# A change to a kernel

A Trainium2 kernel in raw Bass. Each change is traced through the code before it is run; then its result is given, and at the end why.

## The inputs

From the reference program:

~~~python
D_MODEL = 1024
BATCH = 1
SEQ = 256
DEPTH = 2
GRID_W = 64
CTX_LEN = 256
HEAD_DIM = 64
ATTN_SCALE = HEAD_DIM ** -0.5
NA_HEADS = 8
NA_WIDTH = NA_HEADS * HEAD_DIM
WIN_ROWS = 8
WIN_COLS = 16
QCOL_BLK = 16
KCOL_BAND = QCOL_BLK + WIN_COLS
POOL_WINDOWS = (2, 4, 8, 16)
POOL_GROUPS = 4
POOL_GW = 128
POOL_WIDTH = POOL_GROUPS * POOL_GW
SWA_HEADS = 8
SWA_KV_HEADS = 2
SWA_GROUP = SWA_HEADS // SWA_KV_HEADS
SWA_WIDTH = SWA_HEADS * HEAD_DIM
SWA_KV_WIDTH = SWA_KV_HEADS * HEAD_DIM
SWA_WINDOW = 128
SWA_BLK = 128
ROPE_THETA = 10000.0
ROPE_AXIS_DIM = HEAD_DIM // 2
N_BRANCHES = 3
BRANCH_W = 512
IN_DIM = 3 * NA_WIDTH + POOL_WIDTH + SWA_WIDTH + 2 * SWA_KV_WIDTH + N_BRANCHES * D_MODEL
N_GROUPS = 4
EXP_PER_GROUP = 8
N_EXPERTS = N_GROUPS * EXP_PER_GROUP
TOP_K = 2
D_EXPERT = 512
MOE_BLK = 128
N_MOD = 6
NORM_EPS = 1e-6
NEG_INF = -1e30
kernel_name = 'hybrid_natten_pool_swa_hmoe_dit'
_drawn_inputs = setup_inputs
def setup_inputs(seed: int = 0) -> dict:
    key = jax.random.key(seed)
    ks = jax.random.split(key, 23)
    f32 = jnp.float32
    def nrm(k, shape, std):
        return jax.random.normal(k, shape, f32) * std
    D = D_MODEL
    return {
        'x': nrm(ks[0], (BATCH, SEQ, D), 1.0),
        'c': nrm(ks[1], (BATCH, D), 1.0),
        'ctx': nrm(ks[2], (BATCH, CTX_LEN, D), 1.0),
        'c_ctx': nrm(ks[3], (D,), 1.0),
        'w_mod': nrm(ks[4], (DEPTH, D, N_MOD * D), D ** -0.5),
        'b_mod': nrm(ks[5], (DEPTH, N_MOD * D), 0.02),
        'norm1_g': 1.0 + nrm(ks[6], (DEPTH, D), 0.02),
        'norm2_g': 1.0 + nrm(ks[7], (DEPTH, D), 0.02),
        'w_in': nrm(ks[8], (DEPTH, D, IN_DIM), D ** -0.5),
        'rpb_a': nrm(ks[9], (DEPTH, NA_HEADS, 2 * WIN_ROWS - 1, 2 * WIN_COLS - 1), 0.5),
        'w_pool': nrm(ks[10], (DEPTH, POOL_GROUPS, POOL_GW, POOL_GW), POOL_GW ** -0.5),
        'pool_scale': 1.0 + nrm(ks[11], (DEPTH, POOL_WIDTH), 0.1),
        'sink_c': nrm(ks[12], (DEPTH, SWA_HEADS), 1.0),
        'w_branch': nrm(ks[13], (DEPTH, N_BRANCHES, BRANCH_W, D), BRANCH_W ** -0.5),
        'w_out': nrm(ks[14], (DEPTH, D, D), D ** -0.5),
        'w_router_group': nrm(ks[15], (DEPTH, D, N_GROUPS), D ** -0.5),
        'b_router_group': nrm(ks[16], (DEPTH, N_GROUPS), 0.01),
        'w_router_expert': nrm(ks[17], (DEPTH, D, N_EXPERTS), D ** -0.5),
        'b_router_expert': nrm(ks[18], (DEPTH, N_EXPERTS), 0.01),
        'w_exp_gate': nrm(ks[19], (DEPTH, N_EXPERTS, D, D_EXPERT), D ** -0.5),
        'w_exp_up': nrm(ks[20], (DEPTH, N_EXPERTS, D, D_EXPERT), D ** -0.5),
        'w_exp_down': nrm(ks[21], (DEPTH, N_EXPERTS, D_EXPERT, D), D_EXPERT ** -0.5),
        'final_g': 1.0 + nrm(ks[22], (D,), 0.02),
    }
def setup_inputs(seed=0):
    import zlib
    import numpy as np
    out = dict(_drawn_inputs(seed))
    spreads = {}
    factors = {'sink_c': 8.0, 'b_router_expert': 4.341, 'final_g': 8.031, 'b_router_group': 2.904}
    for name, (base, spread) in spreads.items():
        noise = np.random.default_rng([zlib.crc32(name.encode()), seed]).standard_normal(out[name].shape)
        drawn = base * np.exp(spread * noise) if base else spread * noise
        out[name] = jnp.asarray(drawn.astype(out[name].dtype))
    for name, factor in factors.items():
        out[name] = (out[name] * factor).astype(out[name].dtype)
    return out
~~~

## The kernel

This version passes the check below. Parts that the changes do not touch are left out, as marked.

~~~python
from contextlib import ExitStack
import concourse.bass as bass
from concourse import mybir
F32 = mybir.dt.float32
F32R = mybir.dt.float32r
BF16 = mybir.dt.bfloat16
I32 = mybir.dt.int32
U32 = mybir.dt.uint32
ALU = mybir.AluOpType
ACT = mybir.ActivationFunctionType
AX = mybir.AxisListType.X
P = 128
D = 1024
KC = D // P
SEQ = 256
NTOK = 2 * SEQ
DEPTH = 2
HD = 64
SBUF_TOP = 229344
HEADS = 8
ROWS, GW = 4, 64
SCALE = HD ** -0.5
IN_TILES = 5888 // P
COLS = {"aq": 0, "ak": 4, "av": 8, "u": 12, "cq": 16, "ck": 20, "cv": 21, "g": 22}
N_MOD = 6
MB = 384
MOD_BLOCKS, MBC = N_MOD * D // MB, MB // P
FIRST_MODS = -(-2 * D // MB)
WEIGHT_SLOTS = 6
DMA_SCRATCH = 4096
EPS = 1e-6
NEG = -1e30
RPB_REPEATS = GW + 1
NG, EPG = 4, 8
NE = NG * EPG
FE = 512
BLK = 64
HALF = BLK // 2
MORE = 32
AHEAD = 3
LATENT, CONTEXT = slice(0, SEQ), slice(SEQ, NTOK)
CONST_COLS = {"ident": 128, "rot": 128, "mean": 128, "cos": 256, "sin": 256, "colok": 64, "colneg": 64,
# ... lines 43 to 47 left out
NCONST = _at
class Signal:
    def __init__(self, sem, counts):
        self.sem, self.counts, self.n, self.seen = sem, counts, 0, {}
    def tick(self, *step, by=1):
        self.n += by
        self.seen[step] = self.n
        return by
    def at(self, *step):
        return self.counts[step] if self.counts else 1
def mixer_jobs(l):
    both = l == 0
# ... lines 60 to 100 left out
def hybrid_block(nc, t, out, counts=None):
    signals = {}
    y_rows = nc.dram_tensor("y_rows", (3 * NTOK + BLK, D), F32).ap()
    ctx = ExitStack()
    with ctx:
        def sb(name, shape, dt=F32):
            return ctx.enter_context(nc.sbuf_tensor(name, shape, dt))
        def signal(name):
            s = Signal(ctx.enter_context(nc.semaphore(name)), counts and counts[name])
            signals[name] = s
            return s
        def placed(name, shape, at, dt=F32):
            return nc.alloc_sbuf_tensor_at(name, shape, dt, offset=at)
        MOE_AT = SBUF_TOP - 96 * 1024
        ARENA_AT = MOE_AT - 46 * 1024
        HT_AT = ARENA_AT - 4 * KC * NTOK
        WS_AT = HT_AT - WEIGHT_SLOTS * 4 * D
        xt = sb("xt", [P, KC, NTOK])
        ht = placed("ht", [P, KC, NTOK], HT_AT)
        arena = placed("arena", [P, 46 * 256], ARENA_AT)
        moe = placed("moe", [P, 96 * 256], MOE_AT)
        ws = placed("ws", [P, WEIGHT_SLOTS, 8, P], WS_AT)
        aux = sb("aux", [P, 4, 512])
        mrow = sb("mrow", [P, 512])
        ident, rot, mean_w = sb("ident", [P, P]), sb("rot", [P, P]), sb("mean_w", [P, P])
        cos, sin = sb("cos", [P, SEQ]), sb("sin", [P, SEQ])
        colok, colneg = sb("colok", [P, GW]), sb("colneg", [P, GW])
        edge = sb("edge", [P, 4, 16])
        small = sb("small", [P, 32])
        tri_b, ones_b = sb("tri_b", [P, P], BF16), sb("ones_b", [P, P], BF16)
        cond = sb("cond", [P, KC, 32])
        colv = sb("colv", [P, 144])
        modv = sb("modv", [P, DEPTH, 2, N_MOD * KC])
        gain = sb("gain", [P, 2, 2, KC])
        half_gate = sb("half_gate", [P, 2, KC])
        sink, minus_sink = sb("sink", [P, DEPTH, HEADS]), sb("minus_sink", [P, DEPTH, HEADS])
        wr = sb("wr", [P, KC, NG + NE])
        br = sb("br", [P, NG + NE])
        stat = sb("stat", [P, 2, 16])
        eps = sb("eps", [P, 1])
        route_w = sb("route_w", [P, 2, 4])
        dest = sb("dest", [P, 2, 4], U32)
        slots1 = sb("slots1", [P, NTOK])
        n_of = sb("n_of", [1, NE], I32)
        start_of = sb("start_of", [1, NE], I32)
        ps = ctx.enter_context(nc.psum_tensor("ps", [P, 8, 512], F32))
        def part(base, kib, size, *dims, dt=F32):
            v = base[:, int(kib * 256):int((kib + size) * 256)]
            if dt is not F32:
                v = v.bitcast(dt)
            if len(dims) == 2:
                v = v.rearrange("p (a b) -> p a b", b=dims[1])
            if len(dims) == 3:
                v = v.rearrange("p (a b c) -> p a b c", b=dims[1], c=dims[2])
            return v
# ... lines 156 to 170 left out
        ysb = [part(arena, 40 + 2 * i, 2) for i in range(3)]
        sq_tile = [part(arena, 32 + 4 * i, 4, KC, P) for i in range(2)]
        yg = [[part(arena, 16 + 8 * i + 4 * k, 4) for k in range(2)] for i in range(2)]
        act_g = [aux[:, i, 0:256] for i in range(3)]
# ... lines 175 to 197 left out
        ck_raw, rt0, rt1 = prob[0][:, 0, :], prob[0][:, 1, 0:SEQ], prob[0][:, 1, SEQ:]
        sq, rs = [aux[:, i, :] for i in range(3)], aux[:, 3, :]
        swa = aux[:, 3, :].rearrange("p (q k) -> p q k", q=2)
        aux_flat = aux[:, :, :].rearrange("p a b -> p (a b)")
        pad = [aux_flat[:, i * 544:(i + 1) * 544].rearrange("p (s n) -> p s n", s=2) for i in range(2)]
        bias = [aux[:, i, :].rearrange("p (q r k) -> p q r k", q=2, r=ROWS) for i in range(4)]
        tile_bank, score_bank = [ps[:, i, :] for i in range(2)], ps[:, 2:4, :]
        prob_bank = ps[:, 4:6, :].rearrange("p b (k q) -> p (b k) q", q=SEQ)
        pv_bank, misc = ps[:, 6, :], ps[:, 7, :]
# ... lines 207 to 227 left out
        def mod_place(i):
            return i if i < FIRST_MODS else i % 2
        def width(l):
            return NTOK if l == 0 else SEQ
        def streams(l):
            return [(0, LATENT), (1, CONTEXT)] if l == 0 else [(0, LATENT)]
        def kt_of(kind, h):
            return (ck[HD * (h % 2):HD * (h % 2) + HD, h // 4, :] if kind == "c"
                    else ak[HD * (h % 2):HD * (h % 2) + HD, h // 2, :])
        def q_of(kind):
            return cq if kind == "c" else aq
        def v_of(kind, h, tile):
            return (cv[:, tile, HD * (h // 4):HD * (h // 4) + HD] if kind == "c"
                    else av[:, tile, HD * h:HD * h + HD])
# ... lines 242 to 265 left out
        def plan_banks():
            order = [("in", c) for c in range(KC)]
            for l in range(DEPTH):
                for j in mixer_jobs(l):
                    if j[0] == "tile":
                        order.append((l,) + j[1:])
                    if j[0] == "pool":
                        order += [(l, "pool", gr) for gr in range(4)]
                order += [(l, "g2", n) for n in range(KC)] + [(l, "wo", n) for n in range(KC)]
            return {step: i % 2 for i, step in enumerate(order)}
# ... lines 276 to 285 left out
        def high_part(i):
            return w_first if i in firsts else w_hi[:, i % 2]
        def ws_release(l, job):
            if job[0] == "tile":
                return g["tile_done"], (l, job[1], job[2])
            if job[0] == "pool":
                return g["pool_done"], (l, 3)
            if job[0] == "g2":
                return g["gate_done"], (l, job[1])
            if job[0] == "wb" and job[1] == 0 and l == 0:
                return g["branches_ab"], (l, job[2])
            if job[0] == "wb":
                return g["branch_done"], (l, job[2])
            return g["out_done"], (l, job[1])
        block = ctx.enter_context(nc.Block())
        @block.sync
        def _(sp):
            def const(name, dst):
                a, b = CONST_AT[name]
                sp.dma_start(dst, t["consts"][:, a:b]).then_inc(g["consts_in"].sem, g["consts_in"].tick(name, by=16))
# ... lines 306 to 313 left out
            a, b = CONST_AT["mean"]
            sp.dma_start(mean_w[:, :], t["consts"][:, a:b]).then_inc(g["mean_in"].sem, g["mean_in"].tick(by=16))
            sp.dma_start(vec_rows[0:96, 0, :], t["b_mod"].rearrange("l (a p) -> (l a) p", p=P)) \
                .then_inc(g["vecs_in"].sem, g["vecs_in"].tick(0, by=16))
# ... lines 318 to 325 left out
            def load_mod(l, n):
                i = len(mods)
                mods.append((l, n))
                if i >= FIRST_MODS:
                    last = i - FIRST_MODS if i < FIRST_MODS + 2 else i - 2
                    sp.wait_ge(g["modp_done"].sem, g["modp_done"].at(*mods[last]))
                at = mod_place(i)
                sp.dma_start(mw[at], t["w_mod"][l, n]).then_inc(mw_in[at].sem, mw_in[at].tick(l, n, by=16))
            def load_expert(e_src, slot, pieces=range(6)):
                for i in pieces:
                    if i < 4:
                        ks = slice(2 * i, 2 * i + 2)
                        sp.dma_start(wgu[slot][:, ks], e_src(t["w_exp_gate_up"])[:, ks]) \
                            .then_inc(gu_in[slot].sem, 16)
                    else:
                        ks = slice(2 * (i - 4), 2 * (i - 4) + 2)
                        sp.dma_start(wd[slot][:, ks, :], e_src(t["w_exp_down"])[:, ks, :]) \
                            .then_inc(wd_in[slot].sem, 16)
            held = []
            def load_weight(l, src, m, job):
                slot = len(held) % WEIGHT_SLOTS
                if len(held) >= WEIGHT_SLOTS:
                    last, step = held[-WEIGHT_SLOTS]
                    sp.wait_ge(last.sem, last.at(*step))
                sp.dma_start(ws[:, slot, 0:m, :], src).then_inc(ws_in[slot].sem, ws_in[slot].tick(l, job, by=16))
                held.append(ws_release(l, job))
# ... lines 352 to 372 left out
                        def source(w):
                            return w[l, bass.ds(2 * i + slot, 1)].rearrange("a p k n -> (a p) k n")
# ... lines 375 to 378 left out
            sp.wait_ge(g["fin_copied"].sem, g["fin_copied"].at(1))
            sp.wait_ge(g["prep"].sem, g["prep"].at("fin", 1))
            sp.dma_start(out[0].rearrange("(t p) d -> p t d", p=P), hr[:, 0:2, :]) \
                .then_inc(g["out_saved"].sem, g["out_saved"].tick(0, by=16))
            sp.wait_ge(g["out_saved"].sem, 16)
        @block.tensor
        def _(pe):
            free = {}
            def claim(bank):
                if bank in free:
                    s, step = free.pop(bank)
                    pe.wait_ge(s.sem, s.at(*step))
            def next_tile_bank(*step):
                claim(tile_banks[step])
                return tile_banks[step]
            def product(l, job, bank, cols, hi, lo, ready=None, rows=range(KC), hi_at=0):
                slot, w = ws_slots[(l, job)], w_hi[:, split_at[(l, job)] % 2]
                pe.wait_ge(g["w_lo_set"].sem, g["w_lo_set"].at(l, job))
                for i, k in enumerate(rows):
                    if ready:
                        pe.wait_ge(g[ready].sem, g[ready].at(l, k))
                    a_hi, a_lo = hi[:, hi_at + i, 0:cols], lo[:, i, 0:cols]
                    pe.matmul(ps[:, bank, 0:cols], w[:, k, :], a_hi, start=(i == 0), stop=False)
                    pe.matmul(ps[:, bank, 0:cols], w[:, k, :], a_lo, start=False, stop=False)
                    mm = pe.matmul(ps[:, bank, 0:cols], w_lo[:, slot, k, :], a_hi, start=False, stop=(k == rows[-1]))
                return mm
# ... lines 405 to 417 left out
            def weights(l, job):
                slot = ws_slots[(l, job)]
                pe.wait_ge(ws_in[slot].sem, ws_in[slot].at(l, job))
                return ws[:, slot]
# ... lines 422 to 440 left out
            def modp(l, n):
                i = n_mod[0]
                n_mod[0] += 1
                bank, at = (2 + i % 2 if i < FIRST_MODS else 7), mod_place(i)
                claim(bank)
                pe.wait_ge(mw_in[at].sem, mw_in[at].at(l, n))
                for k in range(KC):
                    q = k % 4
                    mm = pe.matmul(ps[32 * q:32 * q + 32, bank, 0:MB], cond[:, k, :], mw[at][:, k, :], start=(k < 4), stop=(k >= 4))
                mm.then_inc(g["modp_done"].sem, g["modp_done"].tick(l, n))
                free[bank] = (g["modp_copied"], (l, n))
            def modt(l, n):
                first = l == 0 and n < FIRST_MODS
                bank, rows = (4 + n % 2, mrows[n % 2]) if first else (7, mrow)
                if first:
                    pe.wait_ge(g["modp_copied"].sem, g["modp_copied"].at(l, n))
                claim(bank)
                for q in range(MBC):
                    mm = pe.transpose(ps[:, bank, q * P:(q + 1) * P], rows[:, q * P:(q + 1) * P], ident[:, :])
                mm.then_inc(g["modt_done"].sem, g["modt_done"].tick(l, n))
                free[bank] = (g["mod_summed"], (l, n))
            def mean(l, which, c):
                w = width(l) if which != "n1" else NTOK
                if c == 0:
                    claim(6)
                pe.wait_ge(g["sq_done"].sem, g["sq_done"].at(l, which, c))
                pe.matmul(pv_bank[:, 0:w], mean_w[:, :], sq[c % 3][:, 0:w], start=(c == 0), stop=(c == KC - 1)) \
                    .then_inc(g["mean_done"].sem, g["mean_done"].tick(l, which, c))
                if c == KC - 1:
                    free[6] = (g["rstd_sqrt"], (l, which))
# ... lines 471 to 480 left out
            for l in range(DEPTH):
# ... lines 482 to 620 left out
                for k in range(KC):
                    pe.wait_ge(g["norm_add"].sem, g["norm_add"].at(l, "n2", k))
                    mm = pe.matmul(ps[0:NG + NE, 6, 0:w_all], wr[:, k, :], ht[:, k, 0:w_all], start=(k == 0), stop=(k == KC - 1))
                mm.then_inc(g["logits_t"].sem, g["logits_t"].tick(l))
# ... lines 625 to 649 left out
                def pick_x(picks, tiles):
                    for tile in tiles:
                        for j in range(2):
                            mm = pe.matmul(ps[BLK * j:BLK * j + BLK, 0, :], picks[:, tile, :], hr[:, tile, 512 * j:512 * j + 512],
                                           start=(tile == 0), stop=(tile == nt - 1))
                    if tile == nt - 1:
                        mm.then_inc(g["xs_done"].sem, 1)
                def turn_x():
                    for c in range(4):
                        mm = pe.transpose(ps[:, 7, c * P:(c + 1) * P], xs[:, c * P:(c + 1) * P], ident[:, :])
                    mm.then_inc(g["xt_done"].sem, 1)
                def gate_up(bank, x, w):
                    for k in range(KC):
                        for j in range(2):
                            at = P * (k % 4) + BLK * (k // 4)
                            mm = pe.matmul(ps[BLK * j:BLK * j + BLK, bank, :].rearrange("p (g n) -> p g n", g=2), x[:, at:at + BLK],
                                           w[:, k, 512 * j:512 * j + 512].rearrange("p (g n) -> p g n", g=2), start=(k == 0), stop=(k == KC - 1))
                    mm.then_inc(g["gu_done"].sem, 1)
                def turn_h(src):
                    for c in range(2):
                        mm = pe.transpose(ps[:, 1, c * P:(c + 1) * P], src[:, c * P:(c + 1) * P], ident[:, :])
                    mm.then_inc(g["hidt_done"].sem, 1)
                def down(bank, src, w, sem):
                    for k in range(4):
                        for j in range(2):
                            mm = pe.matmul(ps[BLK * j:BLK * j + BLK, bank, :], src[:, k % 2, BLK * (k // 2):BLK * (k // 2) + BLK],
                                           w[:, k, 512 * j:512 * j + 512], start=(k == 0), stop=(k == 3))
                    mm.then_inc(sem, 1)
# ... lines 678 to 716 left out
                with pe.Fori(0, NE // 2) as i:
                    for s in range(2):
# ... lines 719 to 737 left out
                        pe.wait_ge(hid_done[s].sem, mine + 2)
                        turn_h(hid[s])
                        pick_x(pick[s], range(nt // 2, nt))
                        pe.wait_ge(g["hidt_copied"].sem, done + 1)
                        pe.wait_ge(y_copied[s].sem, mine + 1)
                        down(4 + s, hid_t[s], wd[s], down_done[s].sem)
                after = (l + 1, "n1") if l + 1 < DEPTH else (l, "fin")
                pe.wait_ge(y_copied[1].sem, 16 * (l + 1) + 1)
                def mean_tile(tile):
                    if tile == 0:
                        claim(6)
                    pe.wait_ge(g["sq_done"].sem, g["sq_done"].at(*after, tile))
                    for c in range(KC):
                        mm = pe.matmul(pv_bank[:, tile * P:(tile + 1) * P], mean_w[:, :], sq_tile[tile % 2][:, c, :],
                                       start=(c == 0), stop=(c == KC - 1))
                    mm.then_inc(g["mean_done"].sem, g["mean_done"].tick(*after, tile))
                for tile in range(nt):
                    banks = 2 + 2 * (tile % 2), 3 + 2 * (tile % 2)
                    for bank in banks:
                        claim(bank)
                    pe.wait_ge(g["comb"].sem, g["comb"].at(l, tile))
                    for c in range(KC):
                        mm = pe.transpose(ps[:, banks[c // 4], (c % 4) * P:(c % 4 + 1) * P], hr[:, tile, c * P:(c + 1) * P], ident[:, :])
                    mm.then_inc(g["comb_turned"].sem, g["comb_turned"].tick(l, tile))
                    for bank in banks:
                        free[bank] = (g["comb_added"], (l, tile))
                    if tile:
                        mean_tile(tile - 1)
                for bank in (2, 3, 4, 5):
                    claim(bank)
                mean_tile(nt - 1)
                free[6] = (g["rstd_sqrt"], after)
            for tile in range(2):
                for half in range(2):
                    for c in range(4):
                        pe.wait_ge(g["fin_scaled"].sem, g["fin_scaled"].at(4 * half + c))
                        mm = pe.transpose(ps[:, 2 + 2 * tile + half, c * P:(c + 1) * P],
                                          ht[:, 4 * half + c, tile * P:(tile + 1) * P], ident[:, :])
                    mm.then_inc(g["fin_turned"].sem, g["fin_turned"].tick(tile, half))
        @block.scalar
        def _(act):
            def chain(ins):
                ins.then_inc(g["achain"].sem, g["achain"].tick())
                act.wait_ge(g["achain"].sem, g["achain"].n)
# ... lines 782 to 786 left out
            def modp_copy(l, n):
                act.wait_ge(g["modp_done"].sem, g["modp_done"].at(l, n))
                if l == 0 and n < FIRST_MODS:
                    if n >= 2:
                        act.wait_ge(g["modt_done"].sem, g["modt_done"].at(l, n - 2))
                    src, dst = ps[:, 2 + n % 2, 0:MB], mrows[n % 2]
                else:
                    prev = (l, n - 1) if n else (l - 1, MOD_BLOCKS - 1)
                    act.wait_ge(g["modt_done"].sem, g["modt_done"].at(*prev))
                    src, dst = misc[:, 0:MB], mrow
                nc.scalar.activation(dst[:, 0:MB], src, ACT.Copy).then_inc(g["modp_copied"].sem, g["modp_copied"].tick(l, n))
            def squares(l, which):
                w = width(l) if which != "n1" else NTOK
                if which == "n1" and l == 0:
                    act.wait_ge(g["in_copied"].sem, g["in_copied"].at(KC - 2))
                    act.wait_ge(g["prep"].sem, g["prep"].at("xt", KC - 1))
                for c in range(KC):
                    if which == "n2":
                        act.wait_ge(g["added"].sem, g["added"].at(l, c))
                        round_weights(l, ("wo", c))
                    if c >= 3:
                        act.wait_ge(g["mean_done"].sem, g["mean_done"].at(l, which, c - 3))
                    nc.scalar.activation(sq[c % 3][:, 0:w], xt[:, c, 0:w], ACT.Square) \
                        .then_inc(g["sq_done"].sem, g["sq_done"].tick(l, which, c))
                root(l, which, KC - 1)
            def root(l, which, last):
                w = width(l) if which != "n1" else NTOK
                act.wait_ge(g["mean_done"].sem, g["mean_done"].at(l, which, last))
                nc.scalar.activation(rs[:, 0:w], pv_bank[:, 0:w], ACT.Sqrt, bias=eps[:, 0:1]) \
                    .then_inc(g["rstd_sqrt"].sem, g["rstd_sqrt"].tick(l, which))
            def round_weights(l, job, ahead=2):
                i = split_at[(l, job)] + ahead
                if i < len(split_order) and split_order[i][0] == l and (l == 0 or split_order[i][1] != ("g2", 1) or job[0] == "g2"):
                    round_item(i)
            def round_item(i):
                item = split_order[i]
                slot = ws_slots[item]
                act.wait_ge(ws_in[slot].sem, ws_in[slot].at(*item))
                if i >= 2 and i - 2 not in firsts:
                    last, step = ws_release(*split_order[i - 2])
                    act.wait_ge(last.sem, last.at(*step))
                m = 4 if item[1][:2] == ("wb", 8) else KC
                nc.scalar.activation(high_part(i)[:, 0:m], ws[:, slot, 0:m, :], ACT.Copy) \
                    .then_inc(g["w_hi_set"].sem, g["w_hi_set"].tick(*item))
            def round_first(l):
                for kind in ("ck", "cv"):
                    round_item(split_at[(l, ("tile", kind, 0))])
            def shift(l, which, first):
                for c in range(KC):
                    act.wait_ge(g["norm_mul"].sem, g["norm_mul"].at(l, which, c))
                    both = streams(0) if which == "n1" else streams(l)
                    for s, cols in both:
                        ins = nc.scalar.activation(ht[:, c, cols], ht[:, c, cols], ACT.Identity,
                                                   bias=modv[:, l, s, first + c:first + c + 1])
                    ins.then_inc(g["norm_add"].sem, g["norm_add"].tick(l, which, c))
                    if which == "n1":
                        act.wait_ge(g["norm_add"].sem, g["norm_add"].at(l, which, c))
                        nc.scalar.activation(ht_hi[:, c, :], ht[:, c, :], ACT.Copy) \
                            .then_inc(g["h_hi"].sem, g["h_hi"].tick(l, c))
            for l in range(DEPTH):
                w_all = width(l)
                if l == 0:
                    act.wait_ge(g["vec_ready"].sem, g["vec_ready"].at("eps"))
                if l == 0:
                    squares(l, "n1")
                if l == 0:
                    for n in range(FIRST_MODS):
                        if n == 4:
                            round_first(0)
                        modp_copy(0, n)
                shift(l, "n1", 0)
                round_item(split_at[(l, ("tile", "cq", 0))])
                for j in mixer_jobs(l):
# ... lines 860 to 938 left out
                def round_merged(n):
                    act.wait_ge(g["merged"].sem, g["merged"].at(l, n))
                    nc.scalar.activation(mt_hi[:, n, 0:w_all], mt[:, n, 0:w_all], ACT.Copy) \
                        .then_inc(g["mt_hi_set"].sem, g["mt_hi_set"].tick(l, n))
# ... lines 943 to 977 left out
                def save_rows(src, row, signal, first=0, rows=BLK):
                    for j in range(2):
                        at = BLK * j + first
                        act.dma_start(y_rows[bass.ds(row, rows), j * 512:(j + 1) * 512], src[at:at + rows, :]) \
                            .then_inc(signal.sem, 16)
                act.wait_ge(g["dest_set"].sem, g["dest_set"].at(l, 2))
                def save_more(row):
                    for j in range(4):
                        act.dma_start(y_rows[bass.ds(row, MORE), 256 * j:256 * j + 256], ysb[2][MORE * j:MORE * j + MORE, 0:256]) \
                            .then_inc(g["yo_saved"].sem, 16)
# ... lines 988 to 1031 left out
                            save_rows(ysb[s], act.snap(row + HALF, min_val=0, max_val=2 * NTOK), g["yt_saved"], first=HALF, rows=HALF)
                            act.reg_add(n_tails, n_tails, 1)
                        act.nop()
                act.wait_ge(y_saved[0].sem, 32 * 16 * (l + 1) + 32)
                act.wait_ge(y_saved[1].sem, 32 * 16 * (l + 1) + 32)
                act.wait_ge(g["yt_saved"].sem, act.snap(n_tails, min_val=0, max_val=64) * 32 + 32)
                act.wait_ge(g["yo_saved"].sem, act.snap(n_more, min_val=0, max_val=64) * 64 + 64)
                act.sem_inc(g["prep"].sem, g["prep"].tick("y", l))
                after = (l + 1, "n1") if l + 1 < DEPTH else (l, "fin")
                def square_tile(tile):
                    act.wait_ge(g["comb_added"].sem, g["comb_added"].at(l, tile))
                    if tile >= 2:
                        act.wait_ge(g["mean_done"].sem, g["mean_done"].at(*after, tile - 2))
                    nc.scalar.activation(sq_tile[tile % 2], xt[:, :, tile * P:(tile + 1) * P], ACT.Square) \
                        .then_inc(g["sq_done"].sem, g["sq_done"].tick(*after, tile))
                act.wait_ge(g["dest_set"].sem, g["dest_set"].at(l, 2))
                for tile in range(nt):
                    got = yg_got[tile % 2]
                    act.wait_ge(got.sem, got.at(l, tile, 1))
                    nc.scalar.activation(hr[:, tile, :], yg[tile % 2][0], ACT.Copy, scale=route_w[:, 0, tile:tile + 1]) \
                        .then_inc(g["comb_half"].sem, g["comb_half"].tick(l, tile))
                    if tile:
                        square_tile(tile - 1)
                if l + 1 < DEPTH:
                    round_first(l + 1)
                square_tile(nt - 1)
                root(*after, nt - 1)
            for tile in range(2):
                act.wait_ge(g["fin_turned"].sem, g["fin_turned"].at(tile, 1))
                nc.scalar.activation(hr[:, tile, 512:1024], ps[:, 3 + 2 * tile, :], ACT.Copy) \
                    .then_inc(g["prep"].sem, g["prep"].tick("fin", tile))
        @block.vector
        def _(dve):
            v = nc.vector
            def chain(ins):
                ins.then_inc(g["dchain"].sem, g["dchain"].tick())
                dve.wait_ge(g["dchain"].sem, g["dchain"].n)
            v.memset(eps[:, :], EPS).then_inc(g["vec_ready"].sem, g["vec_ready"].tick("eps"))
            chain(v.memset(cond[:, :, :], 0.0))
            chain(v.memset(ones_b[:, :], 1.0))
# ... lines 1072 to 1081 left out
            def mod_sum(l, n):
                dve.wait_ge(g["modt_done"].sem, g["modt_done"].at(l, n))
                cols = slice(MBC * n, MBC * n + MBC)
                src = ps[:, 4 + n % 2 if l == 0 and n < FIRST_MODS else 7, 0:MB]
                v.tensor_reduce(modv[:, l, :, cols], src.rearrange("p (q j r) -> p r q j", q=MBC, j=4)[:, 0:2], AX, ALU.add) \
                    .then_inc(g["mod_summed"].sem, g["mod_summed"].tick(l, n))
                dve.wait_ge(g["mod_summed"].sem, g["mod_summed"].at(l, n))
                bm = colv[:, 48 * l + MBC * n:48 * l + MBC * n + MBC].unsqueeze(1).broadcast_to([P, 2, MBC])
                v.tensor_tensor(modv[:, l, :, cols], modv[:, l, :, cols], bm, ALU.add) \
                    .then_inc(g["mod_ready"].sem, g["mod_ready"].tick(l, n))
            def leave_weights(l, job, ahead=2):
                i = split_at[(l, job)] + ahead
                if i < len(split_order) and split_order[i][0] == l and (l == 0 or split_order[i][1] != ("g2", 1) or job[0] == "g2"):
                    leave_item(i)
            def leave_item(i):
                item = split_order[i]
                dve.wait_ge(g["w_hi_set"].sem, g["w_hi_set"].at(*item))
                m = 4 if item[1][:2] == ("wb", 8) else KC
                v.tensor_tensor(w_lo[:, ws_slots[item], 0:m], ws[:, ws_slots[item], 0:m, :], high_part(i)[:, 0:m].bitcast(F32),
                                ALU.subtract).then_inc(g["w_lo_set"].sem, g["w_lo_set"].tick(*item))
            def gains(l, norm):
                dve.wait_ge(g["mod_ready"].sem, g["mod_ready"].at(l, (MOD_BLOCKS if l or norm else FIRST_MODS) - 1))
                first = KC * (1 + 3 * norm)
                for s in range(2):
                    ins = v.scalar_tensor_tensor(gain[:, norm, s, :], modv[:, l, s, first:first + KC], 1.0,
                                                 colv[:, 96 + 16 * norm + KC * l:96 + 16 * norm + KC * (l + 1)], ALU.add, ALU.mult)
                if norm:
                    chain(v.tensor_scalar(half_gate[:, :, :], modv[:, l, :, 2 * KC:3 * KC], 0.5, None, ALU.mult))
                else:
                    chain(ins)
            def reciprocal_rms(l, which):
                w = width(l) if which != "n1" else NTOK
                dve.wait_ge(g["rstd_sqrt"].sem, g["rstd_sqrt"].at(l, which))
                v.reciprocal(rs[:, 0:w], rs[:, 0:w]).then_inc(g["rstd_done"].sem, g["rstd_done"].tick(l, which))
                dve.wait_ge(g["rstd_done"].sem, g["rstd_done"].at(l, which))
            def leave_h(l, c):
                dve.wait_ge(g["h_hi"].sem, g["h_hi"].at(l, c))
                v.tensor_tensor(ht_lo[:, c, :], ht[:, c, :], ht_hi[:, c, :].bitcast(F32), ALU.subtract) \
                    .then_inc(g["h_lo"].sem, g["h_lo"].tick(l, c))
            def scale_norm(l, which):
                w = width(l) if which != "n1" else NTOK
                for c in range(KC):
                    if which == "fin":
                        v.scalar_tensor_tensor(ht[:, c, 0:w], xt[:, c, 0:w], colv[:, 128 + c:129 + c], rs[:, 0:w], ALU.mult, ALU.mult) \
                            .then_inc(g["fin_scaled"].sem, g["fin_scaled"].tick(c))
                        continue
                    for s, cols in (streams(0) if which == "n1" else streams(l)):
                        ins = v.scalar_tensor_tensor(ht[:, c, cols], xt[:, c, cols], gain[:, int(which == "n2"), s, c:c + 1],
                                                     rs[:, cols], ALU.mult, ALU.mult)
                    ins.then_inc(g["norm_mul"].sem, g["norm_mul"].tick(l, which, c))
                    if which == "n1" and c >= 2:
                        leave_h(l, c - 2)
                if which == "n1":
                    leave_h(l, KC - 2)
                    leave_h(l, KC - 1)
            def leave_first(l):
                for kind in ("ck", "cv"):
                    leave_item(split_at[(l, ("tile", kind, 0))])
            reciprocal_rms(0, "n1")
            for n in range(FIRST_MODS):
                if n == 4:
                    leave_first(0)
                mod_sum(0, n)
            for l in range(DEPTH):
                w_all = width(l)
                gains(l, 0)
                if l:
                    gains(l, 1)
                    leave_first(l)
                    reciprocal_rms(l, "n1")
                scale_norm(l, "n1")
                leave_item(split_at[(l, ("tile", "cq", 0))])
                if l == 0:
                    dve.wait_ge(g["consts_in"].sem, g["consts_in"].at("tri"))
                    chain(v.tensor_copy(tri_b[:, :], arena[:, 0:P]))
                last_tr = {}
                for j in mixer_jobs(l):
                    if j[0] == "tile" and j[1] != "ck":
                        leave_weights(l, j)
                    elif j[0] == "rope":
# ... lines 1162 to 1168 left out
                        else:
                            for kv in range(2):
                                rows = slice(HD * kv, HD * kv + HD)
                                for half in range(2):
                                    to = slice(HD * half, HD * half + HD)
                                    v.tensor_copy(ck[to, kv, CONTEXT], ck_raw[rows, CONTEXT])
                                    ins = v.tensor_tensor(ck[to, kv, LATENT], rt0[rows], rt1[rows], ALU.add)
                        ins.then_inc(g["rope_out"].sem, g["rope_out"].tick(l, kind, c))
                        dve.wait_ge(g["rope_out"].sem, g["rope_out"].at(l, kind, c))
                    elif j[0] == "qk":
# ... lines 1179 to 1189 left out
                        if s == "x":
                            for hh in range(2):
                                add = swa[:, h % 2, :] if kind == "c" else bias[h % 4][:, hh].rearrange("p r k -> p (r k)")
                                v.tensor_tensor_reduce(pb[:, hh, 0:SEQ], score_bank[:, hh, 0:SEQ], add, 1.0, NEG, ALU.add, ALU.max,
                                                       st[:, 8 + hh:9 + hh])
# ... lines 1195 to 1234 left out
                def leave_merged(n):
                    dve.wait_ge(g["mt_hi_set"].sem, g["mt_hi_set"].at(l, n))
                    v.tensor_tensor(mt_lo[:, n, 0:w_all], mt[:, n, 0:w_all], mt_hi[:, n, 0:w_all].bitcast(F32), ALU.subtract) \
                        .then_inc(g["mt_lo_set"].sem, g["mt_lo_set"].tick(l, n))
# ... lines 1239 to 1273 left out
                def tmp(at, *dims):
                    a = r[:, at:at + dims[0] * (dims[1] if len(dims) > 1 else 1)]
                    return a.rearrange("p (a b) -> p a b", b=dims[1]) if len(dims) > 1 else a
                def spread(a, m):
                    return a.unsqueeze(2).broadcast_to([P, nt, m])
# ... lines 1279 to 1297 left out
                def top_one_hot(values, best, score, order, top, out, m):
                    chain(v.tensor_reduce(best, values, AX, ALU.max))
                    chain(v.tensor_tensor(score, values, spread(best, m), ALU.is_ge))
                    chain(v.tensor_tensor(score, score, order.unsqueeze(1).broadcast_to([P, nt, m]), ALU.mult))
                    chain(v.tensor_reduce(top, score, AX, ALU.max))
                    chain(v.tensor_tensor(out, score, spread(top, m), ALU.is_equal))
# ... lines 1304 to 1328 left out
                def set_pick(dst, e, first, signal):
                    n = dst.shape[2]
                    v.tensor_tensor(dst[:, 0:nt, :], place1[:, 0:nt, bass.ds(e, 1)].broadcast_to([P, nt, n]),
                                    slots1[:, bass.ds(first, n)].unsqueeze(1).broadcast_to([P, nt, n]), ALU.is_equal) \
                        .then_inc(signal.sem, 1)
                def copy_xs():
                    v.tensor_copy(xs, ps[:, 0, :]).then_inc(g["xs_copied"].sem, 1)
                def copy_xg(i):
                    v.tensor_copy(xg[i], ps[:, 7, :]).then_inc(g["xt_copied"].sem, 1)
# ... lines 1338 to 1355 left out
                chain(v.tensor_reduce(p_grp, gexp, AX, ALU.add))
                chain(v.reciprocal(p_grp, p_grp))
                chain(v.tensor_scalar(w_sum, gap, 1.0, None, ALU.add))
                chain(v.reciprocal(w_sum, w_sum))
                chain(v.tensor_tensor(route_w[:, 0, 0:nt], p_grp, w_sum, ALU.mult))
                v.tensor_tensor(route_w[:, 1, 0:nt], route_w[:, 0, 0:nt], gap, ALU.mult) \
# ... lines 1362 to 1397 left out
                def add_tile(tile):
                    cols, s = slice(tile * P, (tile + 1) * P), tile // 2
                    dve.wait_ge(g["comb_turned"].sem, g["comb_turned"].at(l, tile))
                    for c in range(KC):
                        ins = v.scalar_tensor_tensor(xt[:, c, cols], ps[:, 2 + 2 * (tile % 2) + c // 4, (c % 4) * P:(c % 4 + 1) * P],
                                                     modv[:, l, s, 5 * KC + c:5 * KC + c + 1], xt[:, c, cols], ALU.mult, ALU.add)
                    ins.then_inc(g["comb_added"].sem, g["comb_added"].tick(l, tile))
                for tile in range(nt):
                    dve.wait_ge(g["comb_half"].sem, g["comb_half"].at(l, tile))
                    v.scalar_tensor_tensor(hr[:, tile, :], yg[tile % 2][1], route_w[:, 1, tile:tile + 1], hr[:, tile, :], ALU.mult, ALU.add) \
                        .then_inc(g["comb"].sem, g["comb"].tick(l, tile))
                    if tile:
                        add_tile(tile - 1)
                add_tile(nt - 1)
                dve.wait_ge(g["comb_added"].sem, g["comb_added"].at(l, nt - 1))
            reciprocal_rms(DEPTH - 1, "fin")
            scale_norm(DEPTH - 1, "fin")
            for tile in range(2):
                dve.wait_ge(g["fin_turned"].sem, g["fin_turned"].at(tile, 0))
                v.tensor_copy(hr[:, tile, 0:512], ps[:, 2 + 2 * tile, :]).then_inc(g["fin_copied"].sem, g["fin_copied"].tick(tile))
        @block.gpsimd
        def _(pool):
            q = nc.gpsimd
            def chain(ins):
                ins.then_inc(g["pchain"].sem, g["pchain"].tick())
                pool.wait_ge(g["pchain"].sem, g["pchain"].n)
            for l in range(DEPTH):
                w_all = width(l)
                nt = w_all // P
                if l:
                    pool.wait_ge(g["routed"].sem, g["routed"].at(l - 1))
                for i, (dst, src) in enumerate((
# ... lines 1430 to 1433 left out
                    pool.dma_start(dst, src).then_inc(g["router_in"].sem, g["router_in"].tick(l, i, by=16))
                pool.wait_ge(g["norm_mul"].sem, g["norm_mul"].at(l, "n1", KC - 1))
                a, b = CONST_AT["swa"]
                pool.dma_start(aux[:, 3, :], t["consts"][:, a:b]).then_inc(g["swa_in"].sem, g["swa_in"].tick(l, by=16))
# ... lines 1438 to 1460 left out
                def load_bias(h):
                    if h >= 4:
                        pool.wait_ge(g["max_done"].sem, g["max_done"].at(l, "a", "x", h - 4))
                    elif h == 3:
                        pool.wait_ge(g["max_done"].sem, g["max_done"].at(l, "c", "x", HEADS - 1))
                    for hh in range(2):
                        for j in range(2):
                            row = 7 - (2 * (h % 2) + j)
                            at = ((l * HEADS + 2 * (h // 2) + hh) * 15 + row) * RPB_REPEATS * 31 + 15
                            src = bass.AP(rpb.tensor, at, [[30, GW], [RPB_REPEATS * 31, ROWS], [1, GW]])
                            pool.dma_start(bias[h % 4][GW * j:GW * j + GW, hh], src) \
                                .then_inc(bias_in[h % 4].sem, bias_in[h % 4].tick(l, h, hh, j, by=16))
                load_bias(0)
# ... lines 1474 to 1494 left out
    def put(name, a):
        lo, hi = CONST_AT[name]
        a = np.asarray(a, np.float32).reshape(P, -1)
        c[:, lo:lo + a.shape[1]] = a
# ... lines 1499 to 1533 left out
_INS = ["x", "c", "ctx", "c_ctx", "w_mod", "b_mod", "norm1_g", "norm2_g", "w_in", "rpb_a", "w_pool", "pool_scale",
# ... lines 1535 to 1550 left out
def kernel(**inputs):
# ... lines 1552 to 1556 left out
    arrays["in_rpb_a_dram"] = _np.tile(inputs["rpb_a"], (1, 1, 1, RPB_REPEATS))
    arrays["in_consts_dram"] = constants()
    def build(counts):
        nc = _bacc.Bacc("TRN2", target_bir_lowering=False, num_devices=1, dynamic_dma_scratch_size=DMA_SCRATCH)
        t = {n[3:-5]: nc.dram_tensor(n, a.shape, _mybir.dt.from_np(a.dtype), kind="ExternalInput").ap() for n, a in arrays.items()}
        out = nc.dram_tensor("out_0_dram", (1, SEQ, D), F32, kind="ExternalOutput").ap()
        return nc, hybrid_block(nc, t, out, counts)
# ... lines 1564 to 1568 left out
~~~

## The check

Each version is built for the chip and then run in the instruction-level simulator with its race detector on. The run must end, and the outputs must be finite and agree with the reference within bounds. A version can fail by a data race, a semaphore race, a deadlock, NaN or inf, wrong values, a read of memory that it has not written, or a refusal by the build. The simulator fills memory that was never written with NaN and refuses most reads of bytes that still belong to an earlier tile.

## Change 1, to the kernel above

~~~diff
--- before.py
+++ after.py
@@ -138,6 +138,7 @@
         br = sb("br", [P, NG + NE])
         stat = sb("stat", [P, 2, 16])
         eps = sb("eps", [P, 1])
+        root_one = sb("root_one", [P, 1])
         route_w = sb("route_w", [P, 2, 4])
         dest = sb("dest", [P, 2, 4], U32)
         slots1 = sb("slots1", [P, NTOK])
@@ -744,13 +745,13 @@
                 after = (l + 1, "n1") if l + 1 < DEPTH else (l, "fin")
                 pe.wait_ge(y_copied[1].sem, 16 * (l + 1) + 1)
                 def mean_tile(tile):
-                    if tile == 0:
-                        claim(6)
+                    claim(6 + tile % 2)
                     pe.wait_ge(g["sq_done"].sem, g["sq_done"].at(*after, tile))
                     for c in range(KC):
-                        mm = pe.matmul(pv_bank[:, tile * P:(tile + 1) * P], mean_w[:, :], sq_tile[tile % 2][:, c, :],
+                        mm = pe.matmul(ps[:, 6 + tile % 2, tile * P:(tile + 1) * P], mean_w[:, :], sq_tile[tile % 2][:, c, :],
                                        start=(c == 0), stop=(c == KC - 1))
                     mm.then_inc(g["mean_done"].sem, g["mean_done"].tick(*after, tile))
+                    free[6 + tile % 2] = (g["rstd_sqrt"], after + (tile,))
                 for tile in range(nt):
                     banks = 2 + 2 * (tile % 2), 3 + 2 * (tile % 2)
                     for bank in banks:
@@ -766,7 +767,6 @@
                 for bank in (2, 3, 4, 5):
                     claim(bank)
                 mean_tile(nt - 1)
-                free[6] = (g["rstd_sqrt"], after)
             for tile in range(2):
                 for half in range(2):
                     for c in range(4):
@@ -800,6 +800,8 @@
                 if which == "n1" and l == 0:
                     act.wait_ge(g["in_copied"].sem, g["in_copied"].at(KC - 2))
                     act.wait_ge(g["prep"].sem, g["prep"].at("xt", KC - 1))
+                if which == "n2":
+                    load_roots()
                 for c in range(KC):
                     if which == "n2":
                         act.wait_ge(g["added"].sem, g["added"].at(l, c))
@@ -808,12 +810,14 @@
                         act.wait_ge(g["mean_done"].sem, g["mean_done"].at(l, which, c - 3))
                     nc.scalar.activation(sq[c % 3][:, 0:w], xt[:, c, 0:w], ACT.Square) \
                         .then_inc(g["sq_done"].sem, g["sq_done"].tick(l, which, c))
-                root(l, which, KC - 1)
-            def root(l, which, last):
-                w = width(l) if which != "n1" else NTOK
+                root(l, which, KC - 1, slice(0, w))
+            def root(l, which, last, cols, *tile):
                 act.wait_ge(g["mean_done"].sem, g["mean_done"].at(l, which, last))
-                nc.scalar.activation(rs[:, 0:w], pv_bank[:, 0:w], ACT.Sqrt, bias=eps[:, 0:1]) \
-                    .then_inc(g["rstd_sqrt"].sem, g["rstd_sqrt"].tick(l, which))
+                bank = 6 + tile[0] % 2 if tile else 6
+                nc.scalar.activation(rs[:, cols], ps[:, bank, cols], ACT.Sqrt, bias=eps[:, 0:1]) \
+                    .then_inc(g["rstd_sqrt"].sem, g["rstd_sqrt"].tick(l, which, *tile))
+            def load_roots():
+                nc.scalar.activation(root_one[:, :], eps[:, :], ACT.Sqrt)
             def round_weights(l, job, ahead=2):
                 i = split_at[(l, job)] + ahead
                 if i < len(split_order) and split_order[i][0] == l and (l == 0 or split_order[i][1] != ("g2", 1) or job[0] == "g2"):
@@ -1038,12 +1042,15 @@
                 act.wait_ge(g["yo_saved"].sem, act.snap(n_more, min_val=0, max_val=64) * 64 + 64)
                 act.sem_inc(g["prep"].sem, g["prep"].tick("y", l))
                 after = (l + 1, "n1") if l + 1 < DEPTH else (l, "fin")
+                def root_tile(tile):
+                    root(*after, tile, slice(tile * P, (tile + 1) * P), tile)
                 def square_tile(tile):
                     act.wait_ge(g["comb_added"].sem, g["comb_added"].at(l, tile))
                     if tile >= 2:
                         act.wait_ge(g["mean_done"].sem, g["mean_done"].at(*after, tile - 2))
                     nc.scalar.activation(sq_tile[tile % 2], xt[:, :, tile * P:(tile + 1) * P], ACT.Square) \
                         .then_inc(g["sq_done"].sem, g["sq_done"].tick(*after, tile))
+                load_roots()
                 act.wait_ge(g["dest_set"].sem, g["dest_set"].at(l, 2))
                 for tile in range(nt):
                     got = yg_got[tile % 2]
@@ -1052,10 +1059,13 @@
                         .then_inc(g["comb_half"].sem, g["comb_half"].tick(l, tile))
                     if tile:
                         square_tile(tile - 1)
+                    if tile >= 2:
+                        root_tile(tile - 2)
                 if l + 1 < DEPTH:
                     round_first(l + 1)
                 square_tile(nt - 1)
-                root(*after, nt - 1)
+                root_tile(nt - 2)
+                root_tile(nt - 1)
             for tile in range(2):
                 act.wait_ge(g["fin_turned"].sem, g["fin_turned"].at(tile, 1))
                 nc.scalar.activation(hr[:, tile, 512:1024], ps[:, 3 + 2 * tile, :], ACT.Copy) \
@@ -1114,6 +1124,12 @@
                 dve.wait_ge(g["rstd_sqrt"].sem, g["rstd_sqrt"].at(l, which))
                 v.reciprocal(rs[:, 0:w], rs[:, 0:w]).then_inc(g["rstd_done"].sem, g["rstd_done"].tick(l, which))
                 dve.wait_ge(g["rstd_done"].sem, g["rstd_done"].at(l, which))
+            def reciprocal_tile(l, which, tile):
+                cols = slice(tile * P, (tile + 1) * P)
+                dve.wait_ge(g["rstd_sqrt"].sem, g["rstd_sqrt"].at(l, which, tile))
+                v.reciprocal(rs[:, cols], rs[:, cols]).then_inc(g["rstd_done"].sem, g["rstd_done"].tick(l, which, tile))
+                if tile == (4 if which == "n1" else 2) - 1:
+                    dve.wait_ge(g["rstd_done"].sem, g["rstd_done"].at(l, which, tile))
             def leave_h(l, c):
                 dve.wait_ge(g["h_hi"].sem, g["h_hi"].at(l, c))
                 v.tensor_tensor(ht_lo[:, c, :], ht[:, c, :], ht_hi[:, c, :].bitcast(F32), ALU.subtract) \
@@ -1148,7 +1164,8 @@
                 if l:
                     gains(l, 1)
                     leave_first(l)
-                    reciprocal_rms(l, "n1")
+                    for tile in range(2, 4):
+                        reciprocal_tile(l, "n1", tile)
                 scale_norm(l, "n1")
                 leave_item(split_at[(l, ("tile", "cq", 0))])
                 if l == 0:
@@ -1408,9 +1425,12 @@
                         .then_inc(g["comb"].sem, g["comb"].tick(l, tile))
                     if tile:
                         add_tile(tile - 1)
+                    if tile >= 2:
+                        reciprocal_tile(l + 1, "n1", tile - 2)
                 add_tile(nt - 1)
                 dve.wait_ge(g["comb_added"].sem, g["comb_added"].at(l, nt - 1))
-            reciprocal_rms(DEPTH - 1, "fin")
+            for tile in range(2):
+                reciprocal_tile(DEPTH - 1, "fin", tile)
             scale_norm(DEPTH - 1, "fin")
             for tile in range(2):
                 dve.wait_ge(g["fin_turned"].sem, g["fin_turned"].at(tile, 0))
~~~

### Trace

1. The diff, in order.
- `root_one = sb("root_one", [P, 1])`: one new fp32 column.
- PE `mean_tile`: bank 6 for every tile becomes bank `6 + tile % 2`, with `claim` and `free` per tile. The old `free[6]` line after the loop goes.
- ACT `squares`: `load_roots()` before the "n2" squares. `root` now takes columns and an optional tile, and ticks `rstd_sqrt` per tile.
- ACT combine: `load_roots()`, `root_tile(tile - 2)` in the loop, then two roots at the end.
- DVE: `reciprocal_tile`. Layer 0's combine does tiles 0 and 1, layer 1's start does 2 and 3, and the "fin" pair comes last.

2. Space for `root_one`. `MOE_AT` = 229344 - 98304 = 131040, `ARENA_AT` = 83936, `HT_AT` = 67552, `WS_AT` = 42976. Printed `sb` tensors:
- xt 16384, aux 8192, mrow 2048, three squares 1536, cos and sin 2048, colok and colneg 512: 30720.
- edge 256, small 128, tri_b and ones_b 512, cond 1024, colv 576, modv 768, gain 128, half_gate 64, two sinks 128: 34304.
- wr 1152, br 144, stat 128, eps 4, route_w 32, dest 32, slots1 2048, n_of and start_of 256: 38100.

With the 4096-byte scratch this is 42196, plus some padding. About 700 bytes remain below `WS_AT`, and the new tile takes 4, or 32 if padded. Lines 156 to 170 are left out; the printed sum fits.

3. `load_roots` reads `eps` and writes `root_one`. Who writes `eps`? The DVE memset, with `vec_ready("eps")`. ACT waits for it at l = 0 before its first work, and nothing printed rewrites it. Both operands are SBUF fp32 [128,1], legal for ScalarE. Nothing reads `root_one`. It is written again in each layer, always by ACT. Between two writes ACT waits on `mean_done`, whose matmul waited on an `sq_done` from a later ACT instruction; the Trainium skill states that ACT's queue is strict FIFO. The rewrites are ordered.

4. Layer 0 combine, nt = 4, PE. Tile 0: transposes. Tile 1: transposes, then mean 0 into bank 6, cols 0:128. Tile 2: transposes, mean 1 into bank 7, cols 128:256. Tile 3: transposes, mean 2 into bank 6 after `claim(6)` on `rstd_sqrt(after, 0)`. Last: `claim` of 2 to 5, then mean 3 into bank 7 after `rstd_sqrt(after, 1)`.

ACT: tile 0 half; tile 1 half, square 0; tile 2 half, square 1, root 0; tile 3 half, square 2, root 1; then `round_first(1)`, square 3, root 2, root 3.

DVE: comb 0; comb 1, add 0; comb 2, add 1, recip 0; comb 3, add 2, recip 1; add 3; in layer 1, recip 2 and 3.

5. Can these wait in a circle? Root 0 needs mean 0, which needs comb 1 and sq 0; both precede ACT's root 0 without needing anything after it. DVE recip 0 stands before comb 3 and needs root 0, which is issued before half 3. Root 1 needs mean 1, which needs PE's transposes of tile 2 (comb 2) and sq 1. Square 2 before it needs add 2 and mean 0; add 2 needs comb 3 and transposes of tile 2, and precedes recip 1. PE's mean 2 needs sq 2 and root 0. PE's final claims need add 3, which follows recip 1, which needs root 1, which does not need mean 2. Square 3 needs add 3 and mean 1. Root 2 needs mean 2 and root 3 needs mean 3; mean 3's `claim(7)` wants only root 1. No cycle.

`round_first(1)` is in its old place before square 3. It waits on weight loads and releases of older items, and DVE's `leave_first(1)` consumes it before recip 2. Roots 2 and 3 come after it on ACT, but nothing that `round_first` waits for in the printed lines depends on them.

6. Bank 7, newly used: could MoE readers still be in it at mean 1? `copy_xg` reads `ps[:, 7, :]` on DVE after `turn_x`. Mean 1 waits `sq_done(after, 1)`, and ACT's square 1 waits `comb_added(l, 1)`, issued on DVE after its whole expert loop. Vector and Scalar queues are strict FIFO, so any earlier read of bank 7 by either engine has finished. A stale `free[7]` entry popped by `claim(7)` names an earlier event, so it adds no forward wait.

7. Bank overlap during the roots. The Trainium skill says that two engines on the same bank and quadrant collide even at disjoint columns. ACT reads bank 6 for root 0 while PE may write bank 7. PE returns to bank 6 only with mean 2, after `rstd_sqrt(after, 0)`. Mean 3 reopens bank 7 after root 1. Root 2 and mean 3 use different banks. Each tile's group starts with `start=(c == 0)` and finishes before another opens in that bank, so cleared written-bits break no open sum. `root` reads `ps[:, bank, cols]` with the same columns and bank.

8. After layer 0, who next uses bank 7? The free entry is root 3. Even where unseen users omit a claim, products in layer 1 need `h_hi`/`h_lo`, these need `norm_mul`, and that needs recip 3, hence root 3. Could layer 1's `modp` come earlier? It claims bank 7, and `gains(l, 1)` at the start of layer 1 awaits its final block. Lines 482 to 620 are left out.

9. `rs` is `aux[:, 3, :]` and is now written earlier. Is something else live there? Root 0 waits mean 0, behind PE's expert loop; ACT and DVE are past theirs, and ACT has waited for all y saves. Printed `act_g` uses aux 0 to 2, `sq_tile` arena 32 to 40, `yg` arena 16 to 32. Pool's load of `aux[:, 3, :]` waits `norm_mul(l, "n1", KC - 1)`, later than all four reciprocals. Views at 175 to 197 are left out in part. Root 1 writes cols 128:256 while recip 0 works on 0:128: disjoint.

10. Does `scale_norm` see complete reciprocals? Only the last tile waits on `rstd_done`, tile 3 for "n1" and tile 1 for "fin". The count is cumulative and all earlier ticks come from DVE, so that wait covers tiles 0 to 3. `rstd_sqrt` has ACT as its sole incrementer; DVE waits with the same keys `(1, "n1", tile)` that `root` ticks. `root_tile` unpacks `after` correctly, with `tile` as `last`.

11. Layer 1, nt = 2. ACT: half 0; half 1, square 0; square 1, root 0, root 1. PE: transposes 0, 1, mean 0 bank 6, claims, mean 1 bank 7. DVE never enters `tile >= 2`, so no key `(2, "n1", ...)` is asked. After the loop it does "fin" 0 and 1, then reads `rs[:, 0:256]`, all written. Roots do not wait for DVE's "fin" reciprocals. The final transposes use banks 2 to 5, away from 6 and 7, and follow `comb_added` claims.

12. Non-tile callers remain consistent: `root(l, which, KC - 1, slice(0, w))` reads bank 6 and ticks `(l, which)`, as `mean`'s `free[6]` and `reciprocal_rms` expect for (0, "n1") and "n2". No printed line asks for the dropped keys (1, "n1") or (1, "fin").

13. Weighing: no printed fault found. The riskiest new access is mean 1's write to bank 7 after the expert loop, closed by `pe.wait_ge(g["sq_done"].sem, g["sq_done"].at(*after, tile))`; the next is the bank's reuse, closed by `claim(6 + tile % 2)`. The remaining doubt lies in unseen aliases of `aux` and unseen users of the old keys. The forecast is that the check is met.

Verdict before the run: it passes the check (chance of passing: 87 in 100).

### Result

The version passed the check. It also gave the right result on a Trainium2 chip.

## Why change 1 passed

A near version failed with a data race:

~~~text
PsumBankConflict: PSUM bank conflict (core 0): PE WRITE(ps) and the earlier Activation READ(ps) both use PSUM bank 6, partitions 0-31, and nothing orders them: the earlier instruction is Activation instruction #603 and engine PE is only synchronized with Activation instructions through #602.
Prior Instruction I-7668 : ACT Activation wait:S[mean_done]>=17 out=[dt.float32@aux_set+1536:[[2048, 128], [1, 128]]] in=[dt.float32@ps_set+3072:[[4096, 128], [1, 128]], dt.float32@eps_set:[[1, 128], [1, 1]], 1, 0] func=ActivationFunctionType.Sqrt  update:S[rstd_sqrt]++1
[cut]
~~~

From that version to this one:

~~~diff
--- before.py
+++ after.py
@@ -746,11 +746,11 @@
                 pe.wait_ge(y_copied[1].sem, 16 * (l + 1) + 1)
                 def mean_tile(tile):
-                    if tile == 0:
-                        claim(6)
+                    claim(6 + tile % 2)
                     pe.wait_ge(g["sq_done"].sem, g["sq_done"].at(*after, tile))
                     for c in range(KC):
-                        mm = pe.matmul(pv_bank[:, tile * P:(tile + 1) * P], mean_w[:, :], sq_tile[tile % 2][:, c, :],
+                        mm = pe.matmul(ps[:, 6 + tile % 2, tile * P:(tile + 1) * P], mean_w[:, :], sq_tile[tile % 2][:, c, :],
                                        start=(c == 0), stop=(c == KC - 1))
                     mm.then_inc(g["mean_done"].sem, g["mean_done"].tick(*after, tile))
+                    free[6 + tile % 2] = (g["rstd_sqrt"], after + (tile,))
                 for tile in range(nt):
                     banks = 2 + 2 * (tile % 2), 3 + 2 * (tile % 2)
@@ -768,5 +768,4 @@
                     claim(bank)
                 mean_tile(nt - 1)
-                free[6] = (g["rstd_sqrt"], after + (nt - 1,))
             for tile in range(2):
                 for half in range(2):
@@ -815,5 +814,6 @@
             def root(l, which, last, cols, *tile):
                 act.wait_ge(g["mean_done"].sem, g["mean_done"].at(l, which, last))
-                nc.scalar.activation(rs[:, cols], pv_bank[:, cols], ACT.Sqrt, bias=eps[:, 0:1]) \
+                bank = 6 + tile[0] % 2 if tile else 6
+                nc.scalar.activation(rs[:, cols], ps[:, bank, cols], ACT.Sqrt, bias=eps[:, 0:1]) \
                     .then_inc(g["rstd_sqrt"].sem, g["rstd_sqrt"].tick(l, which, *tile))
             def load_roots():
~~~

The easiest break is the overlap of one tile's root with the next tile's mean. In layer 0, ACT issues square 1 and then root 0. PE's mean 1 waits only `g["sq_done"].at(*after, tile)`, so it can write while root 0 still reads PSUM. The alternation `ps[:, 6 + tile % 2, ...]`, matched by `bank = 6 + tile[0] % 2 if tile else 6`, puts root 0 on bank 6 and mean 1 on bank 7. Root 2 with mean 3, and layer 1's root 0 with mean 1, are parted the same way. Mean 2 returns to bank 6 only after `claim(6 + tile % 2)` on tile 0's `rstd_sqrt`.

The near version kept every tile in `pv_bank`, bank 6, and claimed it only at tile 0. Its message names an Activation Sqrt waiting `mean_done`>=17. Eight "n1" ticks, eight "n2" ticks and one tile make 17, so this is layer 0's root 0. PE was synchronized only through #602, likely square 1, and the Sqrt is #603. The PE write is likely mean 1.

The rule is in the message and the PSUM skill page: two engines on one bank and quadrant need an order, even at disjoint columns.

The trace in hindsight. The forecast was right. Step 7 decided it: root 0 on bank 6 beside mean 1 on bank 7, then mean 2 held by `rstd_sqrt(after, 0)`. The near version's message confirms that this overlap is real. Step 13 ranks mean 1's entry to bank 7 after the expert loop as the riskiest access; the near run points to the root and mean overlap of step 7 instead. Steps 2, 5, 6, 8 and 9 leaned on left-out lines or a guess (padding, unseen weight releases, users of bank 7 and views of `aux`). The pass settles those doubts for the checker. The chip run gave the right result.

To carry over. When one root over all columns is split into a root per tile, check that the next tile's matmul, released by an ACT instruction issued before that root, writes another PSUM bank or waits for the root.
